# A change to a kernel

A Trainium2 kernel in Tile. Each change is traced through the code before it is run; then its result is given, and at the end why.

## The inputs

From the reference program:

~~~python
D_MODEL = 1024
BATCH = 1
SEQ = 1024
DEPTH = 1
GRID_W = 64
CTX_LEN = 256
HEAD_DIM = 64
N_Q_HEADS = 8
N_KV_HEADS = 2
GROUP = N_Q_HEADS // N_KV_HEADS
WINDOW = 128
BLOCK = 128
ROPE_THETA = 10000.0
N_FOURIER_GROUPS = 4
FOURIER_GROUP_CH = 128
FOURIER_W = N_FOURIER_GROUPS * FOURIER_GROUP_CH
Q_W = N_Q_HEADS * HEAD_DIM
KV_W = N_KV_HEADS * HEAD_DIM
IN_W = Q_W + 2 * KV_W + FOURIER_W + 2 * D_MODEL
D_FF = 2816
CONV_WIDTH = 3
EPS = 1e-6
NEG = -1e30
kernel_name = "hybrid_swa_fnet_convffn_dit_block"
_drawn_inputs = setup_inputs
def setup_inputs(seed: int = 0) -> dict:
    key = jax.random.key(seed)
    ks = jax.random.split(key, 19)
    f32 = jnp.float32
    D = D_MODEL
    def nrm(k, shape, s):
        return jax.random.normal(k, shape, f32) * s
    return {
        'x': nrm(ks[0], (BATCH, SEQ, D), 1.0),
        'c': nrm(ks[1], (BATCH, D), 1.0),
        'ctx': nrm(ks[2], (BATCH, CTX_LEN, D), 1.0),
        'c_ctx': nrm(ks[3], (D,), 1.0),
        'w_mod': nrm(ks[4], (DEPTH, D, 6 * D), 0.5 * D ** -0.5),
        'b_mod': nrm(ks[5], (DEPTH, 6 * D), 0.01),
        'g_pre1': 1.0 + nrm(ks[6], (DEPTH, D), 0.05),
        'g_post1': 1.0 + nrm(ks[7], (DEPTH, D), 0.05),
        'g_pre2': 1.0 + nrm(ks[8], (DEPTH, D), 0.05),
        'g_post2': 1.0 + nrm(ks[9], (DEPTH, D), 0.05),
        'w_in': nrm(ks[10], (DEPTH, D, IN_W), D ** -0.5),
        'sink': nrm(ks[11], (DEPTH, N_Q_HEADS), 0.5),
        'w_pa': nrm(ks[12], (DEPTH, Q_W, D), Q_W ** -0.5),
        'w_pf': nrm(ks[13], (DEPTH, FOURIER_W, D), FOURIER_W ** -0.5),
        'w_out': nrm(ks[14], (DEPTH, D, D), D ** -0.5),
        'w_up': nrm(ks[15], (DEPTH, D, 2 * D_FF), D ** -0.5),
        'conv_w': nrm(ks[16], (DEPTH, CONV_WIDTH, D_FF), CONV_WIDTH ** -0.5),
        'conv_b': nrm(ks[17], (DEPTH, D_FF), 0.01),
        'w_down': nrm(ks[18], (DEPTH, D_FF, D), D_FF ** -0.5),
    }
def setup_inputs(seed=0):
    import zlib
    import numpy as np
    out = dict(_drawn_inputs(seed))
    spreads = {}
    factors = {'b_mod': 3.678,
     'g_pre1': 3.364,
     'g_post1': 3.702,
     'g_pre2': 2.998,
     'g_post2': 3.798,
     'sink': 64.0,
     'conv_b': 28.297}
    for name, (base, spread) in spreads.items():
        noise = np.random.default_rng([zlib.crc32(name.encode()), seed]).standard_normal(out[name].shape)
        drawn = base * np.exp(spread * noise) if base else spread * noise
        out[name] = __import__('jax').numpy.asarray(drawn.astype(out[name].dtype))
    for name, factor in factors.items():
        out[name] = (out[name] * factor).astype(out[name].dtype)
    return out
~~~

## The kernel

This version passes the check below. Parts that the changes do not touch are left out, as marked.

~~~python
import math
from contextlib import ExitStack
import numpy as np
import concourse.bass as bass
import concourse.tile as tile
from concourse import mybir
from concourse._compat import with_exitstack
F = mybir.dt.float32
R = mybir.dt.float32r
AF = mybir.ActivationFunctionType
ALU = mybir.AluOpType
AX = mybir.AxisListType
P = 128
D = 1024
# ... lines 15 to 17 left out
KT = D // P
NH, NKV, HD, GRP = 8, 2, 64, 4
# ... lines 20 to 30 left out
def block_kernel(ctx: ExitStack, tc: tile.TileContext, t: dict, out: bass.AP, dbg: dict):
    nc = tc.nc
    PSUM = bass.MemoryType.PSUM
    def pool(name, bufs=1, side=None, space=None):
# ... lines 35 to 45 left out
    def s(name, dtype=F):
        return spool.tile([P, 512], dtype, tag="s", name=name, bufs=40)
    load = nc.sync.dma_start
    store = nc.sync.dma_start
    copy = nc.scalar.copy
    def tt(out, a, b, op, eng=None):
        return (eng or nc.vector).tensor_tensor(out=out, in0=a, in1=b, op=op)
    def add(out, a, b, eng=None):
        return tt(out, a, b, ALU.add, eng)
    def sub(out, a, b, eng=None):
        return tt(out, a, b, ALU.subtract, eng)
    def mul(out, a, b, eng=None):
        return tt(out, a, b, ALU.mult, eng)
    def split(hi, lo, src, lo_eng=None):
        copy(hi, src)
        sub(lo, src, fbits(hi), lo_eng)
    def mm3(ps, a, b, start, stop):
        (ah, al), (bh, bl) = a, b
        nc.tensor.matmul(ps, ah, bh, start=start, stop=False, skip_group_check=True)
        nc.tensor.matmul(ps, ah, bl, start=False, stop=False, skip_group_check=True)
        nc.tensor.matmul(ps, al, bh, start=False, stop=stop, skip_group_check=True)
    ident = const.tile([P, P], F, name="ident")
    load(out=ident, in_=t["ident"])
# ... lines 69 to 72 left out
    ax = const.tile([P, 2, KT], F, name="ax")
    sx = const.tile([P, 2, KT], F, name="sx")
    a2 = const.tile([P, KT], F, name="a2")
    s2 = const.tile([P, KT], F, name="s2")
# ... lines 77 to 85 left out
    def tiny(name, n, bufs=4, dtype=F):
        return small.tile([P, n], dtype, tag=f"ty{n}", name=name, bufs=bufs)
    def rstd_of(parts, name, fill=None):
        v = tiny(f"v{name}", 1, 16)
        add(v, parts[:, 0:1], parts[:, 1:2])
        nc.vector.tensor_scalar(out=v, in0=v, scalar1=1.0 / D, scalar2=EPS, op0=ALU.mult, op1=ALU.add)
# ... lines 92 to 98 left out
        nc.vector.scalar_tensor_tensor(out=n1, in0=r, scalar=v, in1=r, op0=ALU.mult, op1=ALU.mult)
        nc.vector.tensor_scalar(out=n1, in0=n1, scalar1=-0.5, scalar2=1.5, op0=ALU.mult, op1=ALU.add)
# ... lines 101 to 103 left out
    def rstd_steps(parts, name):
        v, sq, r, n1, r2 = (tiny(f"{n}{name}", 1, 16) for n in ("v", "sq", "r", "n1", "r2"))
        def one():
            add(v, parts[:, 0:1], parts[:, 1:2])
            nc.vector.tensor_scalar(out=v, in0=v, scalar1=1.0 / D, scalar2=EPS, op0=ALU.mult, op1=ALU.add)
            nc.scalar.activation(out=sq, in_=v, func=AF.Sqrt)
        def two():
            nc.vector.reciprocal(out=r, in_=sq)
            nc.vector.scalar_tensor_tensor(out=n1, in0=r, scalar=v, in1=r, op0=ALU.mult, op1=ALU.mult)
            nc.vector.tensor_scalar(out=n1, in0=n1, scalar1=-0.5, scalar2=1.5, op0=ALU.mult, op1=ALU.add)
            mul(r2, r, n1)
        return one, two, r2
    def transpose8(xn, psf, name):
        res = []
        for kh in range(2):
            pt = psf(f"pt{name}{kh}")
            for k in range(4):
                nc.tensor.transpose(pt[:, k * P:(k + 1) * P], xn[kh][:, k * P:(k + 1) * P], ident)
            res.append(pt)
        return res
    MOV = {"P1": "B11", "P2": "B21", "P3": "B22", "P4": "T4n", "P5": "T1", "P6": "T2", "P7": "T3"}
    OPS = ("B11", "B21", "T2", "T1", "T3", "T4n", "B22")
    def hb_tiles(hp, ops, n, ta="ha", tb="hb"):
# ... lines 127 to 132 left out
    def hb_puts(hb, o, srcs, eng=None):
        for i, ks in ((0, slice(0, 3)), (1, slice(3, 4))):
            for c, src in srcs.items():
                split(*(x[i][:, :, c * P:(c + 1) * P] for x in hb[o]), src.rearrange("p (k n) -> p k n", k=4)[:, ks, :], eng)
    def hb_part(hb, o, cs, k0, k1, eng=None):
        for c, src in cs.items():
            for i, (a, b) in enumerate(((0, 3), (3, 4))):
                a, b = max(a, k0), min(b, k1)
                if a < b:
                    split(*(x[i][:, a - 3 * i:b - 3 * i, c * P:(c + 1) * P] for x in hb[o]),
                          src[:, a * P:b * P].rearrange("p (k n) -> p k n", n=P), eng)
    def moving(hb):
        return {o: [[a[:, 0, :], a[:, 1, :], a[:, 2, :], b[:, 0, :]] for a, b in hb[o]] for o in hb}
    START = [(j, p) for p in ("P1", "P2", "P5", "P6", "P7") for j in range(3)] + [(0, "P4"), (0, "P3")]
    STA = {"P1": "A11", "P2": "A12", "P3": "S4", "P4": "A22", "P5": "S1", "P6": "S2", "P7": "S3"}
    BANK = {"P1": "X", "P6": "X", "P7": "X", "P4": "X", "P5": "Y", "P3": "Y", "P2": "Z"}
    FIRST = {"P1", "P5", "P2"}
    def wino_items(n, start=()):
        items = list(start)
        for i in range(n + 1):
            for p in ("P1", "P2", "P4", "P3", "P6", "P5", "P7"):
# ... lines 154 to 157 left out
    def wino(pairs, items, psf, hooks, slots=False, seng=None):
# ... lines 159 to 162 left out
        def do_fetch(j, p):
# ... lines 164 to 175 left out
            for x, src in zip(st[j][p], parts):
                load(out=fbits(x), in_=src)
        def do_load(j, keys=("A11", "A21", "A12", "A22")):
# ... lines 179 to 183 left out
        def do_add(j, o):
# ... lines 185 to 187 left out
            if o == "S1":
                d[o] = s(f"{o}_{nm}")[:, :w]
                add(d[o], d["A21"], d["A22"], seng[0])
            elif o == "S3":
                d[o] = d["A21"]
                sub(d[o], d["A11"], d["A21"], seng[0])
            elif o == "S2":
                d[o] = d["A11"]
                sub(d[o], d["S1"], d["A11"], seng[0])
            else:
                d[o] = d["A12"]
                sub(d[o], d["A12"], d["S2"], seng[0])
        def do_conv(j, p, eng=None):
# ... lines 201 to 204 left out
            split(*st[j][p], st[j][STA[p]], eng)
            if not ready(j):
                rest(j)
        def rest(j):
            if "P1" in st[j] and "S3" in st[j]:
                do_add(j, "S2")
                if "P2" in st[j] and "hold" not in st[j]:
                    do_add(j, "S4")
        def do_mm(j, p, ks=None):
            d, (_, _, nm, hb, nk) = st[j], pairs[j]
            b = BANK[p]
            if p in FIRST and not (ks and ks[0]):
                d[b] = psf(f"{b}_{nm}")
            hi, lo = d[p]
            bh, bl = hb[MOV[p]]
            for k in ks or range(nk):
                mm3(d[b], (hi[:, k * P:(k + 1) * P], lo[:, k * P:(k + 1) * P]), (bh[k], bl[k]),
                    p in FIRST and k == 0, k == nk - 1)
        def do_evac(j, p):
            d, ev, nm = st[j], pairs[j][1], pairs[j][2]
            if p in ("P1", "P6", "P7"):
                d["s" + p] = s(f"sn{p}_{nm}")
                copy(d["s" + p], d["X"])
            q = {"P2": (11, "Z", "sP1"), "P3": (12, "Y", "sP6"), "P4": (21, "X", None), "P7": (22, "Y", "sP7")}.get(p)
            return ev(q[0], d[q[1]], d.get(q[2])) if q else None
        def do_hi(j, p):
            if p in st[j] or ("half", p) in st[j]:
                return
            nm, w = pairs[j][2], pairs[j][4] * P
            st[j]["half", p] = (s(f"h{p}_{nm}", R)[:, :w], s(f"l{p}_{nm}", R)[:, :w])
            copy(st[j]["half", p][0], st[j][STA[p]])
        def do_lo(j, p):
            if p in st[j]:
                return
            st[j][p] = hi, lo = st[j].pop(("half", p))
            sub(lo, st[j][STA[p]], fbits(hi))
# ... lines 241 to 243 left out
        def at_item(k, *fns):
            due.setdefault(k, []).extend(fns)
# ... lines 246 to 253 left out
        def ahead(k):
# ... lines 255 to 263 left out
            for i in range(k + 1, min(k + 6, m)):
                j = items[i][0]
                if not ready(j) and j not in seen["a"]:
                    seen["a"].add(j)
                    do_add(j, "S1")
                    do_add(j, "S3")
                    rest(j)
            for n, fn in ((4, do_lo), (5, do_hi)):
                for i in range(k + 1, min(k + n, m)):
                    if fn is do_lo and ("half", items[i][1]) not in st[items[i][0]] and items[i][1] not in st[items[i][0]]:
                        do_hi(*items[i])
                    fn(*items[i])
        def run2(k0, k1):
            for k in range(k0, k1):
# ... lines 278 to 284 left out
                if p in ("P1", "P6", "P7"):
                    d["s" + p] = s(f"sn{p}_{nm}")
                    copy(d["s" + p], d["X"])
                    if ready(j):
                        at_item(k + 1, lambda ev=ev, q={"P1": 11, "P6": 12, "P7": 22}[p], x=d["s" + p]: ev(q, None, x))
                q = {"P2": (11, "Z", "sP1"), "P3": (12, "Y", "sP6"), "P4": (21, "X", None), "P7": (22, "Y", "sP7")}.get(p)
# ... lines 291 to 295 left out
        def lead(k):
            for ahead, what in ((11, "l"), (5, "a"), (3, "c")):
                if 0 <= k + ahead < m:
# ... lines 299 to 304 left out
                    elif j not in seen[what]:
# ... lines 306 to 308 left out
                        else:
                            do_add(j, "S1")
                            do_add(j, "S3")
# ... lines 312 to 317 left out
        def after(k):
            for fn in later.pop(k, ()):
                fn()
            if post.get(k):
                fn = post.pop(k)()
                if fn:
                    later.setdefault(k + 2, []).append(fn)
# ... lines 325 to 333 left out
        def mm(k, ks=None):
            do_mm(*items[k], ks)
        def evac(k, late=False):
            post[k + 1] = do_evac(*items[k])
            if not late:
                after(k)
# ... lines 340 to 343 left out
        return run, lead, main, do_load, do_conv, do_add, mm, evac, after, st
    psA = pool("psA", 1, space=PSUM)
    def ps(name):
        return psA.tile([P, 512], F, tag="ps", name=name, bufs=8)
    for r0 in range(0, VROWS, P):
# ... lines 349 to 351 left out
        pv = ps(f"pv{r0}")
        nc.tensor.transpose(pv[:, :nr], vt[:nr, :P], ident[:nr, :nr])
        copy(vec[:, r0:r0 + nr], pv[:, :nr])
    nc.scalar.activation(out=sv, in_=vec[:, VC:VC + 16], func=AF.Sigmoid)
    nc.scalar.activation(out=small.tile([P, 1], F, name="warm"), in_=sv[:, 0:1], func=AF.Sqrt, scale=0.0)
    mul(sv, sv, vec[:, VC:VC + 16])
    hbp = pool("hb1", 1, side="right")
    hb = hb_tiles(hbp, ("B11", "T1"), 4, "ga", "gb")
    misc = pool("miscW", 1, side="left")
    sv32 = misc.tile([P, KT, 32], F, name="sv32")
# ... lines 362 to 364 left out
    nc.vector.tensor_reduce(out=sel, in_=ident.rearrange("p (g c) -> p c g", g=4)[:, 0:2, :], op=ALU.add, axis=AX.X)
    x_in = t["x"]
    w_mod = t["w_mod"]
    hraw = {}
# ... lines 369 to 372 left out
    xs, wms = {}, {}
    junk = misc.tile([P, 512], F, tag="junk", name="junk")
    def x_load(tk):
        xs[tk] = [s(f"x{tk}{i}") for i in range(2)]
        for i in range(2):
            load(out=xs[tk][i], in_=x_in[tk * P:(tk + 1) * P, i * 512:(i + 1) * 512])
# ... lines 379 to 381 left out
    def wm_stage(q):
        for k in range(KT):
            i = q % 2 * 8 + k
            if i == 15:
                a = misc.tile([P, 512], F, tag="wm", name=f"wm{q}", bufs=6)
            else:
                if i % 3 == 0:
                    st_.append(hbp.tile([P, 3, 512], F, tag="ha", name=f"ws{q}{i}", bufs=10))
                a = st_[-1][:, i % 3, :]
            wms[q, k] = a
            wm_quarter(a, q, k)
    st_ = []
    def x_square(tk):
        if tk % 2 == 0:
            xss[tk] = tiny(f"ss{tk}", 4, 16)
        ss = xss[tk - tk % 2]
        for i in range(2):
            nc.scalar.activation(out=junk, in_=xs[tk][i], func=AF.Square, accum_out=ss[:, tk % 2 * 2 + i:tk % 2 * 2 + i + 1])
    xss, xr_ = {}, {}
    def x_norm(tk, fill=()):
        fill = list(fill)
        def between():
            if fill:
                fill.pop(0)()
        ss, nm = xss[tk], f"x{tk}"
        v, sq, r, n1 = (tiny(f"{n}{nm}", 2, 8) for n in ("v", "sq", "r", "n1"))
        add(v, ss[:, 0:4:2], ss[:, 1:4:2])
        nc.vector.tensor_scalar(out=v, in0=v, scalar1=1.0 / D, scalar2=EPS, op0=ALU.mult, op1=ALU.add)
        nc.scalar.activation(out=sq, in_=v, func=AF.Sqrt)
        between()
        nc.vector.reciprocal(out=r, in_=sq)
        mul(n1, r, r)
        mul(n1, n1, v)
        between()
        nc.vector.tensor_scalar(out=n1, in0=n1, scalar1=-0.5, scalar2=1.5, op0=ALU.mult, op1=ALU.add)
        mul(r, r, n1)
        for t_ in range(2):
            xr_[tk + t_] = r[:, t_:t_ + 1]
        for f in fill:
            f()
    def x_scale(tk, h, eng):
        if eng is None:
# ... lines 424 to 449 stand in the diff
    def mod_rows(q, ks):
        if ks[0] == 0:
            modp[q] = ps(f"mr{q}")
        for k in ks:
            g = k % 4 * 32
            nc.tensor.matmul(modp[q][g:g + 32, :], sv32[:, k, :], wms[q, k], start=k < 4, stop=k >= 4, skip_group_check=True)
    def mod_copy(q):
        rows = s(f"mc{q}")
        nc.vector.tensor_copy(rows, modp[q])
        modp[q] = rows
    def mod_turn(q):
        pm = ps(f"pm{q}")
        for i in range(4):
            nc.tensor.matmul(pm[:, 2 * i:2 * i + 2], modp[q][:, i * P:(i + 1) * P], sel, start=True, stop=True)
        modp[q] = pm
    def mod_vec(q):
        k0, ks = 2 * q, slice(2 * q, 2 * q + 2)
        for c in range(2):
            add(sx[:, c, ks], modp[q][:, c:4:2], vec[:, VSH1 + k0:VSH1 + k0 + 2])
            add(ax[:, c, ks], modp[q][:, 4 + c:8:2], vec[:, VSC1 + k0:VSC1 + k0 + 2])
            nc.vector.scalar_tensor_tensor(out=ax[:, c, ks], in0=ax[:, c, ks], scalar=1.0, in1=vec[:, VG1 + k0:VG1 + k0 + 2],
                                           op0=ALU.add, op1=ALU.mult)
    w_in = t["w_in"]
    ropet = [[misc.tile([P, 512], F, tag=f"rope{i}{h}", name=f"rope{i}{h}") for h in range(2)] for i in range(2)]
    def rope_load():
        for i in range(2):
            for h in range(2):
                load(out=ropet[i][h], in_=t["rope"][i, :, h * 512:(h + 1) * 512])
    SWAP = [(i + 16) % 32 for i in range(32)]
    def w_quads(w, c1, c2):
        def ld(key, q):
            c, kh = (c1, c2)[int(key[1]) - 1], int(key[2]) - 1
            load(out=q.rearrange("p (k c) -> p k c", k=4),
                 in_=w[kh * 512:(kh + 1) * 512, c:c + P].rearrange("(k p) c -> p k c", p=P))
        return ld
    def raw_evac(post, name):
        def ev(q, pst, sn):
            d = s(f"c{q}_{name}")
            if sn is None:
                copy(d, pst)
# ... lines 490 to 493 left out
    def rope_split(src, h, name, dst, r):
        sh = s(f"sh{name}")
        nc.vector.stream_shuffle(sh, src, SWAP)
        mul(sh, sh, ropet[1][h], nc.gpsimd)
        mul(src, src, ropet[0][h])
        add(src, src, sh, nc.gpsimd)
        def done():
            hi, lo = s(f"rh{name}", R), s(f"rl{name}", R)
            split(hi, lo, src)
# ... lines 503 to 523 left out
    mov = moving(hb)
    def w_in_pair(c1, c2, post, nm):
        return (w_quads(w_in, c1, c2), raw_evac(post, nm), nm, mov, 4)
# ... lines 527 to 539 left out
    def at(k, *fns):
        hooks.setdefault(k, []).extend(fns)
    def gate_rows(i, h):
# ... lines 543 to 547 left out
        def done(rows):
            bt, gp = gtr[i, h]
            pg = ps(f"pg{i}{h}")
# ... lines 551 to 557 left out
    def col_vec(w, h):
        def done(rows):
            pc = ps(f"pc{w}{h}")
            for k in range(4):
                nc.tensor.matmul(pc[:, k:k + 1], rows[:, k * P:(k + 1) * P], sel[:, 0:1], start=True, stop=True)
            ks = slice(h * 4, h * 4 + 4)
            if w == 0:
                add(s2[:, ks], pc[:, :4], vec[:, VSH2 + h * 4:VSH2 + h * 4 + 4])
            else:
                add(a2[:, ks], pc[:, :4], vec[:, VSC2 + h * 4:VSC2 + h * 4 + 4])
                nc.vector.scalar_tensor_tensor(out=a2[:, ks], in0=a2[:, ks], scalar=1.0, in1=vec[:, VG2 + h * 4:VG2 + h * 4 + 4],
                                               op0=ALU.add, op1=ALU.mult)
# ... lines 570 to 574 left out
    def ada_load(g, ks, spare=True):
        for k in ks:
            if k < 6 and spare:
                if k % 3 == 0:
                    st_.append(hbp.tile([P, 3, 512], F, tag="ha", name=f"wa{g}{k}", bufs=10))
                wmt[g, k] = st_[-1][:, k % 3, :]
                load(out=wmt[g, k], in_=w_mod[k * P:(k + 1) * P, groups[g][0]:groups[g][0] + 512])
            else:
                wmt[g, k] = wm_load(k, groups[g][0])
    def ada_rows(g, half):
        if half == 0:
            rowp[g] = ps(f"ar{g}")
        for k in range(half * 4, half * 4 + 4):
            o = k % 4 * 32
            nc.tensor.matmul(rowp[g][o:o + 32, :], sv32[:, k, :], wmt[g, k], start=k < 4, stop=k >= 4, skip_group_check=True)
    def ada_copy(g):
        rows = s(f"ac{g}")
        copy(rows, rowp[g])
# ... lines 593 to 601 left out
    for g in (6, 7):
        k0 = 28 + (g - 6) * 10
        for k in range(KT):
            at(k0 + k, lambda g=g, k=k: ada_load(g, (k,), False))
        at(k0 + 8, lambda g=g: ada_rows(g, 0))
        at(k0 + 12, lambda g=g: (ada_rows(g, 1), ada_copy(g)))
# ... lines 608 to 622 left out
    def ctx_turn(i):
        for kh, pt in enumerate(transpose8(cxt[i], ps, f"c{i}")):
            for k in range(4):
                kk = kh * 4 + k
# ... lines 627 to 629 left out
                o, a, b = hcr[kk // 2][:, o:o + P], ax[:, 1, kk:kk + 1], sx[:, 1, kk:kk + 1]
                if kh == 0:
                    nc.scalar.activation(out=o, in_=pt[:, k * P:(k + 1) * P], func=AF.Identity, scale=a, bias=b)
                else:
                    nc.vector.tensor_scalar(out=o, in0=pt[:, k * P:(k + 1) * P], scalar1=a, scalar2=b, op0=ALU.mult, op1=ALU.add)
    def ctx_split():
        for j in range(4):
            hc[j] = (s(f"hch{j}", R), s(f"hcl{j}", R))
            split(*hc[j], hcr[j])
# ... lines 639 to 642 left out
    def fold_group(g):
# ... lines 644 to 649 left out
        sub(tu[:, g:g + 1], pt_[:, o:o + 1], pt_[:, o + 1:o + 2])
        sub(tu2[:, g:g + 1], pt_[:, o + 2:o + 3], pt_[:, o + 3:o + 4])
# ... lines 652 to 654 left out
        sub(fo[:, 1:], f0[:, 1:], f1[:, :0:-1])
# ... lines 656 to 658 left out
        for w, src in enumerate((fe, fo)):
            d = s(f"fd{g}{w}")
            for e, op in enumerate((add, sub) if w == 0 else (sub, add)):
                op(d[:, e * 256 + 1:e * 256 + 256], src[:, 1:256], src[:, 511:256:-1])
# ... lines 663 to 673 left out
    def ctx_kv():
        pkv = [ps(f"pkv{m}") for m in range(2)]
# ... lines 676 to 683 left out
        split(kcs[0][:, :L], kcs[0][:, L:], pkv[0][:, :L])
        vcT.append(s("vcT"))
        copy(vcT[0][:, :L], pkv[1][:, :L])
    kx = where[NP - 5, "P1"] - 14
# ... lines 688 to 690 left out
        at(kx + k, fn)
    vT, dtr = [], {}
    def late_loads(i):
        if i == 0:
            c128.append(s("c128"))
            load(out=c128[0][:, :2 * P], in_=t["dftc"])
            alt.append(s("alt"))
            load(out=alt[0], in_=t["alt"].to_broadcast([P, 512]))
        elif i == 1:
            for j in range(4):
                wkv[j] = s(f"wkv{j}")
                load(out=wkv[j].rearrange("p (k c) -> p k c", k=2),
                     in_=w_in[j * 256:(j + 1) * 256, K0:K0 + 256].rearrange("(k p) c -> p k c", p=P))
        elif i == 2:
            for j in range(4):
                wr = wkv[j]
                wkv[j] = (s(f"wkvh{j}", R), s(f"wkvl{j}", R))
                split(*wkv[j], wr)
        elif i == 3:
            for h in range(2):
                vT.append(s(f"vT{h}"))
                load(out=vT[h], in_=v_d[:, h * 512:(h + 1) * 512])
        else:
            for j in range(2):
                dtr[0, j] = s(f"dt0{j}")
                load(out=dtr[0, j], in_=t["dft"][0, j * P:(j + 1) * P, :])
    c128, alt = [], []
# ... lines 718 to 737 stand in the diff
        rope_load()
        hb.update(hb_tiles(hbp, [o for o in OPS if o not in hb], 10))
        mov.update(moving(hb))
        for tk in range(2):
            x_square(tk)
# ... lines 743 to 900 stand in the diff
            conv(j, "P7")
# ... lines 902 to 917 stand in the diff
            evac(k)
        for k in range(15, 17):
            lead(k)
            mm(k)
            evac(k)
    run(17, NI - 5)
    with tc.manual_schedule():
        lead(NI - 5)
        lead(NI - 4)
        mm(NI - 5)
        evac(NI - 5)
        for i in range(3, 5):
            late_loads(i)
        mm(NI - 4)
        after(NI - 4)
        mm(NI - 3)
        evac(NI - 3)
        c128, alt = c128[0], alt[0]
        ptu = ps("ptu")
        nc.tensor.matmul(ptu[:, :8], c128[:, :P], tu[:, :8], start=True, stop=True)
        nc.tensor.matmul(ptu[:, 8:12], c128[:, P:2 * P], tu[:, 8:12], start=True, stop=True)
        mm(NI - 2)
        mm(NI - 1)
        misc.release()
        hbp.release()
        mid = pool("mid", 1, side="right")
        miscA = pool("miscA", 1, side="left")
# ... lines 945 to 951 left out
        def dft_table(w):
            for j in range(2):
# ... lines 954 to 957 left out
                split(hi, lo, dtr[w, j])
# ... lines 959 to 982 left out
        evac(NI - 2)
        after(NI - 1)
        evac(NI - 1)
# ... lines 986 to 989 left out
    def ps1(name, tag="ps", bufs=2):
        return psB.tile([P, 512], F, tag=tag, name=name, bufs=bufs)
    vst = {}
    def v_stack(i, src):
        pv = ps1(f"pvs{i}", "pt")
        for k in range(2):
            nc.tensor.transpose(pv[:, k * P:(k + 1) * P], src[:, k * P:(k + 1) * P], ident)
# ... lines 997 to 999 left out
        copy(hi[:, :, 0, :], pvv)
        sub(hi[:, :, 1, :], pvv, fbits(hi[:, :, 0, :]))
# ... lines 1002 to 1004 left out
    def dft_chan(g):
        chan[g] = []
        for w in range(2):
            pa_ = ps1(f"pab{g}{w}", "pt")
# ... lines 1009 to 1011 left out
            split(hi, lo, pa_)
            chan[g].append((hi, lo))
    pqs = {}
    def dft_pos(g, wide=False):
# ... lines 1016 to 1020 left out
        for w in range(2):
            for e in range(2):
                for j in range(2):
                    c, cs = e * 2 + j, slice(e * 256, e * 256 + 256)
                    mm3(pq[w][:, cs], tuple(x[:, c * P:(c + 1) * P] for x in chan[g][w]), tuple(x[:, cs] for x in dtab[w, j]), j == 0, j == 1)
    def dft_out(g):
# ... lines 1027 to 1029 left out
        for w, e in ((0, 0), (1, 1)):
            cs = slice(e * 256, e * 256 + 256)
            m = 4 + 4 * w + g
            nc.vector.scalar_tensor_tensor(out=tmp[:, cs], in0=alt[:, :256], scalar=tuo[:, m:m + 1], in1=pq[w][:, cs], op0=ALU.mult, op1=ALU.add)
        sub(o0[:, 0::2], tmp[:, :256], pq[1][:, :256])
        sub(o0[:, 1::2], pq[0][:, 256:], tmp[:, 256:])
# ... lines 1036 to 1038 left out
        for h, o in ((0, o0), (1, o1)):
            four[g, h] = (s(f"fh{g}{h}", R), s(f"fl{g}{h}", R))
            split(*four[g, h], o, None if g == 3 else nc.gpsimd)
    aT = {(kv, h): m4(f"aT{kv}{h}") for kv in range(NKV) for h in range(2)}
    def att_load(b, kv):
        nm = f"{b}{kv}"
        qs = []
        for i, src in enumerate((qh_d, ql_d)):
            q_ = miscA.tile([P, 512], R, tag="q", name=f"qs{nm}{i}", bufs=6)
            for half in range(2):
                load(out=fbits(q_[half * 64:half * 64 + 64, :]).rearrange("p (g q) -> p g q", g=GRP),
                     in_=src[kv * 256:(kv + 1) * 256, b * P:(b + 1) * P].rearrange("(g d) q -> d g q", d=HD))
            qs.append(q_)
        return qs
    class Unit:
        def __init__(self, b, kv):
# ... lines 1055 to 1062 left out
            self.pt, self.parts = {}, {}
        def score(self, g):
# ... lines 1065 to 1072 left out
            p_ = mp(f"p{self.nm}{g}", self.w)
            nc.vector.tensor_tensor_reduce(out=p_, in0=ssc[:, lo:768], in1=self.mk, op0=ALU.add, op1=ALU.max, scale=1.0,
                                           scalar=-3.0e38, accum_out=self.mx[:, g:g + 1])
            self.pt[g] = p_
        def guard(self):
            hs = slice(self.kv * GRP, self.kv * GRP + GRP)
            self.m = tiny(f"nm{self.nm}", 4, 16)
            nc.vector.scalar_tensor_tensor(out=self.m, in0=self.mx, scalar=-SCALE, in1=nsnk[:, hs], op0=ALU.mult, op1=ALU.min)
            self.es, self.sm = tiny(f"es{self.nm}", 4, 16), tiny(f"sm{self.nm}", 4, 16)
            add(self.es, snk[:, hs], self.m)
        def exp(self, g):
            if g == 0:
                nc.scalar.activation(out=self.es, in_=self.es, func=AF.Exp)
            nc.scalar.activation(out=self.pt[g], in_=self.pt[g], func=AF.Exp, scale=SCALE, bias=self.m[:, g:g + 1], accum_out=self.sm[:, g:g + 1])
        def norm(self):
            add(self.sm, self.sm, self.es)
            nc.vector.reciprocal(out=self.sm, in_=self.sm)
            for g in range(GRP):
                nc.gpsimd.tensor_scalar(out=self.pt[g], in0=self.pt[g], scalar1=self.sm[:, g:g + 1], scalar2=1.0, op0=ALU.mult, op1=ALU.mult)
        def turn(self, j):
            pp = ps1(f"pp{self.nm}{j}", "pt")
            for g in range(GRP):
                nc.tensor.transpose(pp[:, g * P:(g + 1) * P], self.pt[g][:, j * P:(j + 1) * P], ident)
            self.parts[j] = (m2(f"ph{self.nm}{j}", R), m2(f"pl{self.nm}{j}", R))
            split(*self.parts[j], pp)
# ... lines 1098 to 1105 left out
        def fold(self):
            tp = m2(f"tp{self.nm}")
            copy(tp[64:128, :], self.po[0:64, :])
# ... lines 1109 to 1118 left out
    def merge_w(w, j, nm, eng=nc.gpsimd, raw=None):
        if raw is None:
            raw = merge_raw(w, j, nm)
        hi, lo = s(f"wh{nm}{j}", R), s(f"wl{nm}{j}", R)
        split(hi, lo, raw, eng)
        return hi, lo
    pfw, pfs = {}, {}
    def pf_load(i):
        j, h = divmod(i, 2)
        if j < KT:
# ... lines 1129 to 1132 left out
    def pf_weights(j):
        if j < KT:
            pfw[j] = merge_w(t["w_pf"], j, "pf", raw=pfw[j])
    pfp = {}
    def pf_tile(i, ks):
        j, h = divmod(i, 2)
        if ks[0] == 0:
            pfp[i] = ps1(f"pf{i}")
        hi, lo = pfw[j]
        for k in ks:
            mm3(pfp[i], (hi[:, k * P:(k + 1) * P], lo[:, k * P:(k + 1) * P]), four[k, h], k == 0, k == 3)
        if ks[-1] == 3:
# ... lines 1145 to 1147 left out
    def att_split(h, js=range(4)):
        for j in js:
            kv, k = divmod(j, 2)
            ah[j, h] = (s(f"ah{j}{h}", R), s(f"al{j}{h}", R))
            split(*ah[j, h], aT[kv, h][:, k * 512:(k + 1) * 512])
    def step(a, b, c, i, late):
        n = len(c.tiles)
        for g in range(6):
            if g == 3 and b:
                b.norm()
            if g < n:
                c.turn(g)
# ... lines 1160 to 1178 left out
    PA = ((0, 0), (1, 0), (0, 1), (1, 1)) + tuple((j, h) for j in range(2, KT) for h in range(2))
    pal, msp = {}, {}
    def pa_load(j, h, alloc):
        pal[j, h] = (alloc(f"sga{j}{h}"), alloc(f"mf{j}{h}"))
        for x, src in zip(pal[j, h], (sga_d, mf_d)):
            load(out=x, in_=src[j * P:(j + 1) * P, h * 512:(h + 1) * 512])
# ... lines 1185 to 1190 left out
    def pa_out(j, h):
# ... lines 1192 to 1196 left out
        copy(msp[j, h][0], mf)
    def pa_low(j, h):
        sub(msp[j, h][1], pal[j, h][1], fbits(msp[j, h][0]))
# ... lines 1200 to 1282 left out
    def ps(name):
        return psC.tile([P, 512], F, tag="ps", name=name, bufs=8)
# ... lines 1285 to 1293 left out
    def wo_load(k, h):
        raw = s(f"wor{k}{h}")
        load(out=raw, in_=t["w_out"][k * P:(k + 1) * P, h * 512:(h + 1) * 512])
        if h == 0:
            if k == 0:
                w0 = [hbl.tile([P, 3, 512], R, tag="ha", name=f"w0a{i}", bufs=4) for i in range(4)]
                w0 = [w0[i][:, j, :] for i in range(4) for j in range(3)]
                w0s.extend(w0 + [hbl.tile([P, 1, 512], R, tag="hb", name=f"w0b{i}", bufs=4)[:, 0, :] for i in range(4)])
# ... lines 1302 to 1304 left out
        copy(wo[k, h][0], raw)
        return lambda: sub(wo[k, h][1], raw, fbits(wo[k, h][0]))
    def merge(i):
        j, h = PA[i]
        pa_mm(j, h, ps(f"pa{j}{h}"))
# ... lines 1310 to 1312 left out
        if i - EARLY < KT:
            low.append(wo_load(i - EARLY, 0))
        if i % 2 == 0 and 4 <= i // 2 + 2 < KT:
            raw, m = merge_raw(t["w_pa"], i // 2 + 2, "pa"), i // 2 + 2
            paw[m] = s(f"whpa{m}", R), s(f"wlpa{m}", R)
            copy(paw[m][0], raw)
            low.append(lambda: sub(paw[m][1], raw, fbits(paw[m][0])))
# ... lines 1320 to 1327 left out
    yp, ry, pt = {}, {}, {}
    for h in range(2):
        load(out=G1[h], in_=gt_d[0, :, h * 512:(h + 1) * 512])
    def y_mm(tk, h, ks=range(KT)):
        if ks[0] == 0:
            yp[tk, h] = ps(f"y{tk}{h}")
        ts_ = slice((tk % 4) * P, (tk % 4) * P + P)
        for k in ks:
            mm3(yp[tk, h], tuple(x[:, ts_] for x in msp[k, tk // 4]), wo[k, h], k == 0, k == KT - 1)
# ... lines 1337 to 1345 left out
    def y_norm(tk, n, fill=()):
# ... lines 1347 to 1353 left out
        nc.vector.tensor_scalar(out=v, in0=v, scalar1=1.0 / D, scalar2=EPS, op0=ALU.mult, op1=ALU.add)
# ... lines 1355 to 1359 left out
        nc.vector.tensor_scalar(out=n1, in0=n1, scalar1=-0.5, scalar2=1.5, op0=ALU.mult, op1=ALU.add)
# ... lines 1361 to 1365 left out
    def y_gate(tk, h):
        z = so(f"z{tk}{h}")
        zn[tk, h] = z
        nc.vector.scalar_tensor_tensor(out=z, in0=yp[tk, h], scalar=ry[tk, 0], in1=G1[h], op0=ALU.mult, op1=ALU.mult)
    def y_res(tk, h, eng):
        add(xr[tk][h], xr[tk][h], zn[tk, h], eng)
    def x_sq(tk, h):
        nc.scalar.activation(out=zn[tk, h], in_=xr[tk][h], func=AF.Square, accum_out=ssy[:, tk + 1, 2 + h:3 + h])
    def z_scale(tk, h, eng=None):
        if eng is None:
            nc.scalar.activation(out=zn[tk, h], in_=xr[tk][h], func=AF.Copy, scale=ry[tk, 1])
        else:
            eng.tensor_scalar(out=zn[tk, h], in0=xr[tk][h], scalar1=ry[tk, 1], scalar2=1.0, op0=ALU.mult, op1=ALU.mult)
    def y_turn(tk):
        pt[tk] = transpose8([zn[tk, h] for h in range(2)], ps, f"z{tk}")
        for kh in range(2):
            h2[tk, kh] = s(f"h2{tk}{kh}")
    def y_affine(tk, kks, eng):
        for kk in kks:
            kh, c = kk // 4, slice(kk % 4 * P, kk % 4 * P + P)
            o, i, a, b = h2[tk, kh][:, c], pt[tk][kh][:, c], a2[:, kk:kk + 1], s2[:, kk:kk + 1]
            if eng is None:
                nc.scalar.activation(out=o, in_=i, func=AF.Identity, scale=a, bias=b)
            else:
                eng.tensor_scalar(out=o, in0=i, scalar1=a, scalar2=b, op0=ALU.mult, op1=ALU.add)
# ... lines 1391 to 1394 left out
    def split_early(c, p):
        return p in ("P1", "P2", "P4") or c == 0
# ... lines 1397 to 1403 left out
    def g_ready(f, p, src):
        hi, lo = s(f"gh{p}{f}", R), s(f"gl{p}{f}", R)
        copy(hi, src)
        return [(1, lambda: sub(lo, src, fbits(hi)) and None), (3, lambda: g_store(f, p, fbits(hi), fbits(lo)))]
    def g_sums(f):
        (a11, a21), (a12, a22) = kept[f - HF], kept[f]
        s1 = s(f"gs{f}")
        early = split_early(place[f % HF][0], "P5")
        def step(p, op, d, a, b):
            return lambda: (op(d, a, b, nc.gpsimd), [(2, lambda: g_ready(f, p, d)) if early else (2, lambda: g_store(f, p, d))])[1]
        return [(0, step("P5", add, s1, a21, a22)), (0, step("P7", sub, a21, a11, a21)),
                (1, step("P6", sub, a11, s1, a11)), (3, step("P3", sub, a12, a12, a11))]
    def up_pair(i, f):
        gt = {}
        def finish():
# ... lines 1419 to 1421 left out
            def scale():
                nc.scalar.activation(out=tb, in_=u[:, 1:1025], func=AF.Identity, scale=cw[1], bias=vec[:, VCB + f:VCB + f + 1])
            def conv():
                nc.vector.scalar_tensor_tensor(out=tb, in0=u[:, 0:1024], scalar=cw[0], in1=tb, op0=ALU.mult, op1=ALU.add)
                nc.vector.scalar_tensor_tensor(out=tb, in0=u[:, 2:1026], scalar=cw[2], in1=tb, op0=ALU.mult, op1=ALU.add)
# ... lines 1427 to 1432 left out
            if f < HF:
                rest = [(4, lambda: g_ready(f, "P1", gt[0]))]
            else:
                rest = [(4, lambda: g_ready(f, "P2", gt[0])), (4, lambda: g_ready(f, "P4", gt[1])), (5, lambda: g_sums(f))]
            scale()
            return [(1, conv), (2, silu), (3, gate)] + rest
        def ev(q, pst, sn):
# ... lines 1440 to 1445 left out
            elif q == 21:
                gt[0] = s(f"gf{f}")
                copy(gt[0], pst)
# ... lines 1449 to 1454 left out
    def d_load(c, kh, n):
        k0, nk = CH[c]
        res = []
        for k in range(nk):
            raw = s(f"wd{c}{kh}{n}{k}")
            r = (kh * HF + k0 + k) * P
# ... lines 1461 to 1463 left out
    def d_place(c, o):
        slot = (c * 7 + OPS.index(o)) % 9
        parts = []
        for i in range(2):
            if slot < 7:
                hp, n = (hbl, 4) if slot < 2 else (hbp, 10)
                a = hp.tile([P, 3, 512], R, tag="ha", name=f"d{o}{c}{i}", bufs=n)
                parts.append([a[:, k, :] for k in range(3)])
            else:
                hp, n = (hbl, 4) if slot == 7 and i == 0 else (hbp, 10)
                parts.append([hp.tile([P, 1, 512], R, tag="hb", name=f"d{o}{c}{i}{k}", bufs=n)[:, 0, :] for k in range(3)])
        dmov[c][o] = parts
    def d_prep(c, jl):
        raw, nk = {}, CH[c][1]
        i0 = pos[jl, "P1"]
        def ld(n, kh, h):
            raw[n] = d_load(c, kh, h)
        def put(o, n, k):
            if k == 0:
                d_place(c, o)
            copy(dmov[c][o][0][k], raw[n][k])
        def put_low(o, n, k):
            sub(dmov[c][o][1][k], raw[n][k], fbits(dmov[c][o][0][k]))
        def diff(d, a, b, k, eng=None):
            if d not in raw:
                raw[d] = [s(f"d{d}{c}{i}") for i in range(nk)]
            sub(raw[d][k], raw[a][k], raw[b][k], eng)
# ... lines 1491 to 1497 left out
        for k in range(nk):
            split_at(i0 + (1 if first else -4) + k, "B11", "11", k)
            split_at(i0 + (3 if first else -1) + k, "B21", "21", k)
            e = 2 if first else 0
            at(i0 + e + k, lambda k=k: diff("11", "12", "11", k, nc.gpsimd))
            at(i0 + e + 1 + k, lambda k=k: diff("T2", "22", "11", k))
            at(i0 + e + 2 + k, lambda k=k: diff("12", "22", "12", k, nc.gpsimd))
            split_at(i0 + (5 if first else 2) + k, "T2", "T2", k)
            split_at(i0 + (7, 5)[not first] + k, "T1", "11", k)
            at(i0 + 6 + k, lambda k=k: diff("T2", "21b", "T2", k, nc.gpsimd))
            split_at(i0 + (9, 8)[not first] + k, "T3", "12", k)
            split_at(i0 + 11 + k, "T4n", "T2", k)
            split_at(i0 + 13 + k, "B22", "22", k)
# ... lines 1511 to 1530 left out
    def down_pair(c, m):
        last = c == len(CH) - 1
        ld = {p: [d[m] for d in g_d[c, p]] for p in STA}
        half = set()
# ... lines 1535 to 1568 left out
    hb, mov = {}, {}
# ... lines 1570 to 1591 left out
    run, ahead, flush, due, pre, conv, sums, mm, evac, st = wino(pairs, items, ps, hooks, True, seng)
    with tc.manual_schedule():
        V = nc.vector
        def t1(c):
            sub(h2[c, 0], h2[c + 4, 0], h2[c, 0])
# ... lines 1597 to 1622 left out
        for tk in range(2):
            y_mm(tk, 0, range(6))
        for tk in range(2):
# ... lines 1626 to 1628 left out
        for tk in range(2):
# ... lines 1630 to 1634 left out
        for tk in range(2, 6):
# ... lines 1636 to 1659 left out
        for tk in (6, 7):
# ... lines 1661 to 1674 left out
        hb.update(hb_tiles(hbl, ("B11", "B21"), 4))
# ... lines 1676 to 1806 left out
def _tables():
    f32 = np.float32
    half = HD // 2
# ... lines 1810 to 1866 left out
~~~

## The check

Each version is built for the chip and then run in the instruction-level simulator with its race detector on. The run must end, and the outputs must be finite and agree with the reference within bounds. A version can fail by a data race, a semaphore race, a deadlock, NaN or inf, wrong values, a read of memory that it has not written, or a refusal by the build. The simulator fills memory that was never written with NaN and refuses most reads of bytes that still belong to an earlier tile. Tile gives a tile its slot at its first write; tiles of one tag take their slots in the order in which the code first writes them, while other ready work may be reordered; a deadlock over slots is found when the kernel is built.

## Change 1, to the kernel above

~~~diff
--- before.py
+++ after.py
@@ -424,26 +424,21 @@
             nc.scalar.activation(out=xs[tk][h], in_=xs[tk][h], func=AF.Identity, scale=xr_[tk])
         else:
             eng.tensor_scalar(out=xs[tk][h], in0=xs[tk][h], scalar1=xr_[tk], scalar2=1.0, op0=ALU.mult, op1=ALU.mult)
-    def affine(out, src, kh, eng, ks):
-        for k in ks:
-            a, b = ax[:, 0, kh * 4 + k:kh * 4 + k + 1], sx[:, 0, kh * 4 + k:kh * 4 + k + 1]
-            o, i = out[:, k * P:(k + 1) * P], src[:, k * P:(k + 1) * P]
-            if eng is None:
-                nc.scalar.activation(out=o, in_=i, func=AF.Identity, scale=a, bias=b)
-            else:
-                eng.tensor_scalar(out=o, in0=i, scalar1=a, scalar2=b, op0=ALU.mult, op1=ALU.add)
-    def x_turn(tk):
-        pt[tk] = transpose8(xs[tk], ps, f"x{tk}")
+    def x_turn(half, k, cs=range(4)):
+        if cs[0] == 0:
+            pt[half, k] = ps(f"x{half}{k}")
+        for c in cs:
+            nc.tensor.transpose(pt[half, k][:, c * P:(c + 1) * P], xs[half * 4 + c][k // 4][:, k % 4 * P:(k % 4 + 1) * P], ident)
     pt = {}
-    def x_raw(tk):
-        hraw[tk, 1] = s(f"hr{tk}1")
-        copy(hraw[tk, 1], pt[tk][1])
-    def x_first(tk, ks=range(4), kh=0, eng=None):
-        if ks[0] == 0:
-            hraw[tk, kh] = s(f"hr{tk}{kh}")
-        affine(hraw[tk, kh], pt[tk][kh], kh, eng, ks)
-    def x_second(tk, ks, eng):
-        affine(hraw[tk, 1], hraw[tk, 1], 1, eng, ks)
+    def x_mod(half, k, eng=None):
+        o, a, b = s(f"hr{half}{k}"), ax[:, 0, k:k + 1], sx[:, 0, k:k + 1]
+        if eng is None:
+            nc.scalar.activation(out=o, in_=pt[half, k], func=AF.Identity, scale=a, bias=b)
+        else:
+            eng.tensor_scalar(out=o, in0=pt[half, k], scalar1=a, scalar2=b, op0=ALU.mult, op1=ALU.add)
+        hraw[half, k] = o
+    def x_put(o, k, src):
+        split(mov[o][0][k], mov[o][1][k], src)
     modp = {}
     sel0 = misc.tile([P, P], F, name="sel0")
     nc.vector.tensor_scalar_mul(sel0, ones, sel[:, 0:1])
@@ -718,20 +713,22 @@
     at(NI - 14, lambda: late_loads(0))
     run, lead, main, pre, conv, sums, mm, evac, after, st = wino(pairs, items, ps, hooks, seng=[nc.vector])
     with tc.manual_schedule():
+        V = nc.vector
         for tk in range(4):
             x_load(tk)
         wm_stage(0)
+        for j in range(2):
+            pre(j, ("A11",))
         wm_stage(1)
-        for j in range(3):
-            pre(j, ("A11",))
-        wm_stage(2)
-        wm_stage(3)
+        pre(2, ("A11",))
         x_load(4)
         x_load(5)
-        pre(0, ("A12",))
+        wm_stage(2)
+        for j in range(2):
+            pre(j, ("A12",))
         x_load(6)
         x_load(7)
-        pre(1, ("A12",))
+        wm_stage(3)
         pre(2, ("A12",))
         for j in range(3):
             pre(j, ("A21", "A22"))
@@ -743,158 +740,165 @@
         x_norm(0)
         for tk in range(2, 4):
             x_square(tk)
-        for tk in range(2):
-            for i in range(2):
-                x_scale(tk, i, nc.vector)
-        x_turn(0)
-        x_turn(1)
+        for i in range(2):
+            for tk in range(2):
+                x_scale(tk, i, V)
+        for k in range(4):
+            x_turn(0, k, range(2))
         x_norm(2)
         mod_rows(0, range(4))
         for tk in range(2, 4):
-            for i in range(2):
-                x_scale(tk, i, nc.vector)
-        x_raw(0)
-        x_raw(1)
-        x_turn(2)
-        x_turn(3)
-        x_raw(2)
-        x_raw(3)
+            x_scale(tk, 0, V)
+        for k in range(4):
+            x_turn(0, k, range(2, 4))
         mod_rows(0, range(4, 8))
+        x_scale(2, 1, None)
+        x_scale(3, 1, None)
+        conv(0, "P1")
         mod_copy(0)
         mod_turn(0)
         mod_vec(0)
-        def alt_(i):
-            return nc.vector if i % 2 else None
-        for c in range(4):
-            x_first(c, (0, 1), 0, alt_(c))
-        hb_part(hb, "B11", {c: hraw[c, 0] for c in (0, 2, 1, 3)}, 0, 2)
-        mod_rows(1, range(8))
+        mod_rows(1, range(4))
+        x_mod(0, 0)
+        x_mod(0, 1, V)
+        x_put("B11", 0, hraw[0, 0])
+        x_put("B11", 1, hraw[0, 1])
+        mm(0, range(2))
+        mod_rows(1, range(4, 8))
         ada_load(0, range(KT))
-        conv(0, "P1")
-        mm(0, range(2))
         mod_copy(1)
         conv(1, "P1")
+        mm(1, range(2))
         mod_turn(1)
         mod_vec(1)
-        for tk in range(4):
-            x_first(tk, (2, 3), 0, alt_(tk))
-        mm(1, range(2))
+        x_mod(0, 2)
+        x_mod(0, 3, V)
         conv(2, "P1")
-        hb_part(hb, "B11", {c: hraw[c, 0] for c in (0, 2, 1, 3)}, 2, 4)
+        x_put("B11", 2, hraw[0, 2])
+        x_put("B11", 3, hraw[0, 3])
         mm(2, range(2))
-        mod_rows(2, range(8))
+        x_square(4)
+        x_turn(0, 4)
+        x_turn(0, 5)
+        x_square(5)
+        mm(0, range(2, 4))
+        mod_rows(2, range(4))
+        x_norm(4)
+        mm(1, range(2, 4))
+        mod_rows(2, range(4, 8))
+        for tk in (4, 5):
+            x_scale(tk, 0, V)
+        mod_copy(2)
         ada_load(1, range(KT))
-        mm(0, range(2, 4))
-        mod_copy(2)
+        mm(2, range(2, 4))
         mod_turn(2)
-        mm(1, range(2, 4))
         mod_vec(2)
-        engs = (nc.vector, None, None, nc.vector)
-        b21 = {c: hraw[c, 1] for c in (0, 1, 3, 2)}
-        for c in range(4):
-            x_second(c, (0, 1), engs[c])
-        mod_rows(3, range(4))
-        mm(2, range(2, 4))
-        mod_rows(3, range(4, 8))
-        ada_load(2, range(KT))
-        hb_part(hb, "B21", b21, 0, 2)
+        x_mod(0, 4)
+        x_mod(0, 5, V)
         conv(0, "P2")
-        mod_copy(3)
-        mod_turn(3)
-        x_square(4)
-        x_square(5)
-        mod_vec(3)
-        def turn(tk, kh):
-            p_ = ps(f"ptx{tk}{kh}")
-            for k in range(4):
-                nc.tensor.transpose(p_[:, k * P:(k + 1) * P], xs[tk][kh][:, k * P:(k + 1) * P], ident)
-            pt.setdefault(tk, {})[kh] = p_
-        def t1(c, eng=None):
-            sub(hraw[c, 0], hraw[c + 4, 0], hraw[c, 0], eng)
-        for c in range(4):
-            x_second(c, (2, 3), engs[c])
-        hb_part(hb, "B21", b21, 2, 4)
-        mm(3)
-        x_norm(4)
-        for tk in (4, 5):
-            x_scale(tk, 0, nc.vector)
-        conv(1, "P2")
+        x_put("B21", 0, hraw[0, 4])
+        x_put("B21", 1, hraw[0, 5])
+        for j in range(3):
+            evac(j)
+        x_turn(0, 6)
+        x_turn(0, 7)
         x_square(6)
         x_square(7)
-        for tk in (4, 5):
-            turn(tk, 0)
-        conv(2, "P2")
-        mm(4)
+        conv(1, "P2")
+        mm(3, range(2))
         x_norm(6)
         for tk in (6, 7):
-            x_scale(tk, 0, nc.vector)
-        for tk in (4, 5):
-            x_first(tk, range(4), 0, alt_(tk))
+            x_scale(tk, 0, V)
+        for k in range(2):
+            x_turn(1, k)
+        mm(4, range(2))
+        mod_rows(3, range(8))
+        mod_copy(3)
+        ada_load(2, range(KT))
+        mod_turn(3)
+        mod_vec(3)
+        x_mod(0, 6)
+        x_mod(0, 7, V)
+        x_put("B21", 2, hraw[0, 6])
+        x_put("B21", 3, hraw[0, 7])
+        conv(2, "P2")
+        mm(3, range(2, 4))
+        def t1(k):
+            sub(hraw[0, k], hraw[1, k], hraw[0, k])
+        for k in range(2):
+            x_mod(1, k, V if k else None)
+        for k in range(2, 4):
+            x_turn(1, k)
+        mm(4, range(2, 4))
+        sums(0, "S1")
+        for k in range(2):
+            t1(k)
+            x_put("T1", k, hraw[0, k])
+        for k in range(2, 4):
+            x_mod(1, k, V if k % 2 else None)
+        mm(5)
+        conv(0, "P5")
+        for k in range(2, 4):
+            t1(k)
+            x_put("T1", k, hraw[0, k])
         ada_rows(0, 0)
-        for tk in (6, 7):
-            turn(tk, 0)
-        for tk in (6, 7):
-            x_first(tk, range(4), 0, alt_(tk))
-        mm(5)
         ada_rows(0, 1)
-        for c in range(4):
-            t1(c)
-        sums(0, "S1")
-        hb_puts(hb, "T1", {c: hraw[c, 0] for c in range(4)})
-        conv(0, "P5")
+        mm(6)
+        for j in range(3, 6):
+            evac(j, True)
         ada_copy(0)
         ada_load(3, range(KT))
+        sums(1, "S1")
+        conv(1, "P5")
         for tk in range(4, 8):
-            x_scale(tk, 1, None)
+            x_scale(tk, 1, V if tk % 2 else None)
+        sums(0, "S3")
+        sums(0, "S2")
+        mm(7)
+        for k in range(4, 6):
+            x_turn(1, k)
+        sums(2, "S1")
+        conv(2, "P5")
         ada_rows(1, 0)
+        for k in range(4, 6):
+            x_mod(1, k, V if k % 2 else None)
         ada_rows(1, 1)
         ada_copy(1)
         ada_load(4, range(KT))
-        for tk in (4, 5):
-            turn(tk, 1)
-        for j in range(3):
-            evac(j)
-        for j in range(3, 6):
-            evac(j, True)
-        sums(1, "S1")
-        conv(1, "P5")
-        for tk in (4, 5):
-            x_first(tk, range(4), 1)
-        mm(6)
-        for tk in (6, 7):
-            turn(tk, 1)
-        sums(2, "S1")
-        conv(2, "P5")
-        for tk in (6, 7):
-            x_first(tk, range(4), 1)
-        mm(7)
-        ada_rows(2, 0)
-        for j in range(3):
+        for k in range(6, 8):
+            x_turn(1, k)
+        mm(8)
+        for j in range(1, 3):
             sums(j, "S3")
             sums(j, "S2")
+        for k in range(2):
+            sub(hraw[0, k], hraw[1, k + 4], hraw[0, k])
+            x_put("T2", k, hraw[0, k])
+        for k in range(6, 8):
+            x_mod(1, k, V if k % 2 else None)
         conv(0, "P6")
-        mm(8)
+        ada_rows(2, 0)
         ada_rows(2, 1)
-        for c in range(4):
-            sub(hraw[c, 0], hraw[c + 4, 1], hraw[c, 0])
-        hb_puts(hb, "T2", {c: hraw[c, 0] for c in range(4)})
+        for k in range(2, 4):
+            sub(hraw[0, k], hraw[1, k + 4], hraw[0, k])
+            x_put("T2", k, hraw[0, k])
         ada_copy(2)
         ada_load(5, range(KT))
+        mm(9)
+        conv(1, "P6")
+        conv(2, "P6")
         ada_rows(3, 0)
         ada_rows(3, 1)
-        conv(1, "P6")
-        conv(2, "P6")
         ada_copy(3)
-        mm(9)
-        ada_rows(4, 0)
         for j in range(4, 9):
             after(j)
+        mm(10)
         evac(9)
-        for c in range(4):
-            sub(hraw[c + 4, 0], hraw[c + 4, 1], hraw[c + 4, 0])
-        mm(10)
+        ada_rows(4, 0)
+        for k in range(4):
+            sub(hraw[1, k], hraw[1, k + 4], hraw[1, k])
+            x_put("T3", k, hraw[1, k])
         ada_rows(4, 1)
-        hb_puts(hb, "T3", {c: hraw[c + 4, 0] for c in range(4)})
         mm(11)
         ada_rows(5, 0)
         for j in range(3):
@@ -902,16 +906,17 @@
         ada_copy(4)
         evac(10)
         evac(11)
-        for c in range(4):
-            sub(hraw[c, 0], hraw[c, 1], hraw[c, 0])
         for k in range(-12, 12):
             lead(k)
         mm(12)
         ada_rows(5, 1)
-        hb_puts(hb, "T4n", {c: hraw[c, 0] for c in range(4)})
+        for k in range(4):
+            sub(hraw[0, k], hraw[0, k], hraw[0, k + 4])
+            x_put("T4n", k, hraw[0, k])
         mm(13)
         mm(14)
-        hb_puts(hb, "B22", {c: hraw[c + 4, 1] for c in range(4)})
+        for k in range(4):
+            x_put("B22", k, hraw[1, k + 4])
         ada_copy(5)
         for k in range(12, 15):
             lead(k)
~~~

### Trace

1. The diff, hunk by hunk.
 - Helpers: `affine`, `x_raw`, `x_first` and `x_second` go. `x_turn(half, k, cs)` transposes channel block k of four token tiles into one PSUM tile of tag "ps". `x_mod` evacuates it into an "s" tile `hr{half}{k}` with ax, sx column k. `x_put` splits into `mov[o]`.
 - Load order: the `pre`, `x_load` and `wm_stage` calls are interleaved differently, and `V` is named.
 - Main prologue: scales, turns, `mod_rows`, `mm(0..4)` halves, `evac` and T1/T2/T3 work are all re-ordered. This touches tags "ps" (8 buffers) and "s" (40 buffers).
 - Tail: T4n and B22 are made per k from `hraw`.

2. Are the operands of the new helpers legal? The transpose input is `xs[half * 4 + c][k // 4][:, k % 4 * P:...]`, [128,128] fp32, with `ident`, and column block c of the output. For half 0, k 5, c 3 it reads tile x3, half 1, columns 128 to 255, and writes columns 384 to 511, so the indices stay in range. `x_mod` reads a full [128,512] PSUM tile on ScalarE or VectorE; neither is GpSimd, which has no PSUM port. `ax[:, 0, k:k + 1]` is a [P,1] scalar. Nothing illegal appears here.

3. Does `x_put` find its destination? `moving` returns, for each operand, a hi list and a lo list with four [P,512] views each: `[a[:, 0, :], a[:, 1, :], a[:, 2, :], b[:, 0, :]]`. So `mov["B11"][0][0]` and `mov["B11"][1][0]` are hi and lo of block 0. `mov.update(moving(hb))` stands before the first `x_put`, so B21 and T2 exist too. `split` gives the hi copy to ScalarE and the lo subtract to VectorE. This closes on those lines.

4. Are the ax columns written before `x_mod` reads them? `mod_vec(q)` writes `ks = slice(2 * q, 2 * q + 2)`. Then q 0 gives columns 0 and 1, q 1 gives 2 and 3, q 2 gives 4 and 5, q 3 gives 6 and 7. `x_mod(0, 0)` follows `mod_vec(0)`, `x_mod(0, 4)` follows `mod_vec(2)`, and `x_mod(0, 6)` follows `mod_vec(3)`. The values come in the right order, and a dependence is set down: the tiles of k 6 and 7 cannot be drained before `mod_vec(3)`.

5. Do the new "ps" lifetimes fit in 8 banks? `psA.tile([P, 512], F, tag="ps", ..., bufs=8)` is 2 KiB per partition, one bank each, and PSUM has eight banks. The first stretch, counting live tiles at each first write:
 - `x_turn(0, k, range(2))` for k 0 to 3: x00, x01, x02, x03, so 4.
 - `mod_rows(0, ...)`: mr0, 5. `mod_copy(0)` ends mr0, pm0 comes and goes with `mod_vec(0)`: 4.
 - `mod_rows(1, range(4))`: mr1, 5. `x_mod(0, 0)` and `x_mod(0, 1)` end x00 and x01: 3.
 - `mm(0, range(2))`: X of pair 0, 4. `mod_copy(1)` ends mr1: 3. `mm(1, range(2))`: X of pair 1, 4. pm1 makes 5, and `mod_vec(1)` returns it to 4.
 - `x_mod(0, 2)` and `x_mod(0, 3)`: 2. `mm(2, range(2))`: X of pair 2, 3.
This part fits, and each release needs only instructions printed before the next demand.

6. The middle stretch. `x_turn(0, 4)` and `x_turn(0, 5)` make 5. mr2 makes 6; `mod_copy(2)` ends it; pm2 makes 6 again and `mod_vec(2)` ends it, 5. `x_mod(0, 4)` and `x_mod(0, 5)` leave 3: the three X tiles.
Does `for j in range(3): evac(j)` release the X tiles? `do_evac` for P1 only does `copy(d["s" + p], d["X"])`. BANK sends P6, P7 and P4 to "X" as well, and FIRST is {P1, P5, P2}, so `do_mm` of P6 takes no new tile: `if p in FIRST and not (ks and ks[0])` is false, and its matmuls accumulate into the same `d["X"]`. The X tiles stay live until much later. The count stays 3.

7. The next stretch, in code order:
 - `x_turn(0, 6)`, `x_turn(0, 7)`: x06 and x07, 5 live.
 - `mm(3, range(2))`. START lists P1 for j 0 to 2, then P2 for j 0 to 2, so item 3 is (0, P2). The call that builds `items` is left out, but the code around it agrees: `conv(0, "P2")` comes before `mm(3)` and `conv(1, "P2")` before `mm(4)`. P2 is in FIRST with BANK "Z", so `Z` of pair 0 is taken: 6 live.
 - `for k in range(2): x_turn(1, k)`: default cs starts at 0, so x10 and x11 are taken: 8 live.
 - `mm(4, range(2))`: item (1, P2), FIRST, `Z` of pair 1: a ninth tile.
 - `mod_rows(3, range(8))`: mr3, a tenth, and later pm3.
At the ninth demand the holders are X0, X1, X2, x06, x07, Z0, x10 and x11.

8. Which holder can be released without Z1 being written? Each one in turn:
 - X0 to X2: next used by the P6 matmuls, `mm(9)` onward, after `mm(4)`.
 - Z0: `mm(3, range(2, 4))` stands after `mm(4, range(2))`, and its evacuation is later still.
 - x06 and x07: their only reads are `x_mod(0, 6)` and `x_mod(0, 7, V)`, which need ax columns 6 and 7 from `mod_vec(3)`. That reads pm3, which is computed from the copy of mr3. Both mr3 and pm3 are "ps" tiles first written after Z1, and tiles of one tag are first written in code order.
 - x10 and x11: their reads are `x_mod(1, k, V if k else None)`, which use only ax columns 0 and 1, ready early. Could these run early? They write hr10 and hr11 of tag "s", whose first writes come after those of hr06 and hr07 in that tag. hr06 and hr07 wait for `mod_vec(3)`. These lines stand in `tc.manual_schedule()` as well, so on ScalarE `x_mod(1, 0)`, written after `x_mod(0, 6)`, cannot pass it.
So no release can occur.

9. The closed loop: Z1 waits for a bank; the only banks that might fall free wait for `x_mod(0, 6)` or later; that waits for `mod_vec(3)`, for pm3, for mr3; mr3 waits behind Z1 in the same tag. Even if Z1 were given a bank, mr3 would need a tenth. The removed text had mr3 copied and `mod_vec(3)` issued before `mm(3)`, and evacuated the four tokens' second-half tiles by `x_raw` without any modulation; neither relief remains.

10. Remaining places, briefly. T1 uses `sub(hraw[0, k], hraw[1, k], hraw[0, k])` for k 0 to 3 after `x_mod(1, k)`, as does T2 with `hraw[1, k + 4]` after its `x_mod`. T4n is `hraw[0, k] - hraw[0, k + 4]` with `hraw[0, k]` overwritten by T1 and T2 first, so it holds second-half minus T2 algebra, the same chain as the removed lines. Modulation over a k block matches the token-wise form. No value fault is seen. These places lie behind the loop in any case.

11. Weighing: the PSUM slot loop depends only on the printed order, the eight-buffer tag and the FIRST set, and it holds on every schedule. It is met when the slots are assigned, before any simulation. No other fault competes. The forecast is a deadlock over the "ps" slots at `mm(4, range(2))`.

Verdict before the run: it deadlocks (chance of passing: 4 in 100).

### Result

The version deadlocked.

~~~text
DeadlockException: Deadlock detected!
Tile wa23_598 (needed by I-599, InstDMACopy from kernel.py::576) is waiting for a slot of tag 'ha' of pool 'hb1' (bufs=10); all of that tag's slots are held by B21a0_240, B21a1_241, wa00_372, wa03_376, wa10_479, wa13_483, wa20_594, ws26_196, ws312_216, ws39_212.
Tile Z_g1_576 (needed by I-577, InstMatmult from kernel.py::64) is waiting for a slot of tag 'ps' of pool 'psA' (bufs=8); all of that tag's slots are held by X_g0_361, X_g1_390, X_g2_420, Z_g0_545, x06_526, x07_531, x10_566, x11_571.
If the tiles on a line above must be live at the same time, raise bufs= for their tag or give some of them another tag.
  line 1868, in kernel: with tile.TileContext(nc, schedule_with_timeline_sim=True) as tc:
~~~

## Trying a fix

Steps 7 to 9 found it: Z_g1_576 is the ninth "ps" demand, and the holders printed are theirs. The "ha" line follows: wa23_598 needs ws26_196, ws39_212 or ws312_216, which `mod_rows(3, ...)` reads. `x_turn(1, 0)` and `x_turn(1, 1)` must follow `x_mod(0, 7, V)`.

~~~diff
--- before.py
+++ after.py
@@ -810,6 +810,4 @@
         for tk in (6, 7):
             x_scale(tk, 0, V)
-        for k in range(2):
-            x_turn(1, k)
         mm(4, range(2))
         mod_rows(3, range(8))
@@ -824,4 +822,6 @@
         conv(2, "P2")
         mm(3, range(2, 4))
+        for k in range(2):
+            x_turn(1, k)
         def t1(k):
             sub(hraw[0, k], hraw[1, k], hraw[0, k])
~~~

At `mod_rows(3, range(8))` the holders become three X tiles, x06, x07, Z0 and Z1; mr3 makes eight, and pm3 takes its place. The two `x_mod` calls leave five, then x10 and x11 make seven. Later, Y0 reaches eight beside ar0, which fits. By then "ha" stays within ten. The main risk is tag "s": near `ada_copy(1)` about 37 to 39 of 40 are live, a count that likely holds but rests partly on left-out lines. Chance of passing: 77 in 100.

The patched version gave wrong values.

~~~text
output 0 (1, 1024, 1024): relative error 8.957e-01 (under 2e-2 is asked for); farthest at (0, 435, 607): -8.988533020019531 for 11.712209701538086
~~~

### A second try, on top of the first

The first deadlock is gone: the version builds and runs to the end. A sign fault that it hid now shows as relative error 8.957e-01 in output 0. The removed line made T4n with `sub(hraw[c, 0], hraw[c, 1], hraw[c, 0])`, that is B21 minus T2, since `hraw[c, 0]` holds T2 by then. The change writes `sub(hraw[0, k], hraw[0, k], hraw[0, k + 4])`, T2 minus B21. P4, whose moving operand is T4n, therefore adds its product to "X" with the wrong sign, and block 21 of each pair is wrong. Step 10 names that difference and wrongly calls it the same chain. `d_prep` confirms the order with `diff("T2", "21b", "T2")`. T1, T2 and T3 keep their old order, so only this subtraction needs its operands exchanged.

~~~diff
--- before.py
+++ after.py
@@ -912,5 +912,5 @@
         ada_rows(5, 1)
         for k in range(4):
-            sub(hraw[0, k], hraw[0, k], hraw[0, k + 4])
+            sub(hraw[0, k], hraw[0, k + 4], hraw[0, k])
             x_put("T4n", k, hraw[0, k])
         mm(13)
~~~

T4n becomes B21 minus T2, as before the change, so P4 regains its sign and block 21 of each pair its value. Tiles, engines, instruction order and slot counts stay as in the version that ran, and the output still overwrites T2 in place, so no new deadlock or race is expected. What remains is a further value fault among the reordered lines; following B11, B21, T1, T2, T3 and B22 through them shows none. Chance of passing: 95 in 100.

The patched version passed the check.

The pass confirms both repairs: the first patch alone ended the deadlock, and the operand exchange then ended the value error. It was not run on a chip. The patch cures both faults and gives up starting x10 and x11 before `mod_rows(3, range(8))`. "must follow" in the first try is too strong: with `mod_turn(3)` issued first, x11 could wait for `x_mod(0, 6)`. The "s" count there partly guesses at left-out lines.

## Why change 1 failed

Two rules decide the case. By the check's rules, tiles of one tag are first written in code order, so a holder whose last read depends on a later tile of its own tag can never give that tile its slot. Before change 1, `mod_vec(3)` stood ahead of `mm(3)`, which protected these lines.

The second rule is arithmetic: exchanging the operands of a subtraction negates its result. The removed line that made T4n protected the sign of P4.

On a chip. The build stops while the instructions are being ordered, so no program exists and nothing reaches a chip.

The trace in hindsight. The forecast of a deadlock was right, and steps 7 to 9 decided it. Step 7 rested on the left-out order of `items`; Z_g1 in the message settles that `mm(4, range(2))` takes it.

Step 10 is false in "it holds second-half minus T2 algebra", "the same chain as the removed lines" and "No value fault is seen": the subtraction that makes T4n has its operands reversed. The deadlock hid this; the run of the first try showed wrong values, and the patched version, with the operands exchanged, passed.

To carry over. When a re-ordering moves the first write or the last read of a tile, count the live tiles of its tag at each first write, and where they fill the tag, ask whether at least one holder can be released without the tile that waits or one that comes later in the same tag. When a subtraction is rewritten, compare its operand order with the removed line.
